# A change to a kernel

A Trainium2 kernel in raw Bass. Each change is traced through the code before it is run; then its result is given, and at the end why.

## The inputs

From the reference program:

~~~python
D_MODEL = 1024
BATCH = 1
SEQ = 512
DEPTH = 2
HEAD_DIM = 64
N_Q_HEADS = 16
N_KV_HEADS = 4
Q_PER_KV = N_Q_HEADS // N_KV_HEADS
WINDOW = 128
BLOCK = 128
ROPE_THETA = 10000.0
ATTN_Q_W = N_Q_HEADS * HEAD_DIM
ATTN_KV_W = N_KV_HEADS * HEAD_DIM
CONV_DIM = D_MODEL
CONV_WIDTH = 31
IN_COLS = ATTN_Q_W + 2 * ATTN_KV_W + 2 * CONV_DIM + 2 * D_MODEL
N_KEYS = 128
N_EXPERTS = N_KEYS * N_KEYS
N_RET_HEADS = 8
D_KEY = 256
HALF_KEY = D_KEY // 2
TOPK_HALF = 16
TOPK = 16
PEER_CHUNK = 128
EPS = 1e-6
NEG_INF = -1e30
kernel_name = "hybrid_swa_conformer_peer_adaln"
_drawn_inputs = setup_inputs
def setup_inputs(seed: int = 0) -> dict:
    key = jax.random.key(seed)
    ks = jax.random.split(key, 24)
    f32 = jnp.float32
    D = D_MODEL
    def nrm(k, shape, scale):
        return jax.random.normal(k, shape, f32) * scale
    x = jax.random.normal(ks[0], (BATCH, SEQ, D), f32)
    c = jax.random.normal(ks[1], (BATCH, D), f32)
    offset = jax.random.randint(ks[2], (BATCH, 1), 0, 1024, dtype=jnp.int32)
    positions = (jnp.arange(SEQ, dtype=jnp.int32)[None, :] + offset).astype(jnp.int32)
    return {
        "x": x,
        "c": c,
        "positions": positions,
        "ada_w": nrm(ks[3], (DEPTH, D, 6 * D), 0.5 * D ** -0.5),
        "ada_b": nrm(ks[4], (DEPTH, 6 * D), 0.01),
        "norm_mix_g": 1.0 + nrm(ks[5], (DEPTH, D), 0.05),
        "w_in": nrm(ks[6], (DEPTH, D, IN_COLS), D ** -0.5),
        "q_norm_g": 1.0 + nrm(ks[7], (DEPTH, HEAD_DIM), 0.05),
        "k_norm_g": 1.0 + nrm(ks[8], (DEPTH, HEAD_DIM), 0.05),
        "attn_sinks": nrm(ks[9], (DEPTH, N_Q_HEADS), 0.5),
        "w_o_attn": nrm(ks[10], (DEPTH, ATTN_Q_W, D), ATTN_Q_W ** -0.5),
        "conv_w": nrm(ks[11], (DEPTH, CONV_WIDTH, CONV_DIM), CONV_WIDTH ** -0.5),
        "conv_b": nrm(ks[12], (DEPTH, CONV_DIM), 0.01),
        "conv_ln_g": 1.0 + nrm(ks[13], (DEPTH, CONV_DIM), 0.05),
        "conv_ln_b": nrm(ks[14], (DEPTH, CONV_DIM), 0.01),
        "w_o_conv": nrm(ks[15], (DEPTH, CONV_DIM, D), CONV_DIM ** -0.5),
        "w_out": nrm(ks[16], (DEPTH, D, D), D ** -0.5),
        "norm_ffn_g": 1.0 + nrm(ks[17], (DEPTH, D), 0.05),
        "peer_w_query": nrm(ks[18], (DEPTH, D, N_RET_HEADS * D_KEY), D ** -0.5),
        "peer_sub_keys": nrm(ks[19], (DEPTH, N_RET_HEADS, 2, N_KEYS, HALF_KEY), HALF_KEY ** -0.5),
        "peer_u": nrm(ks[20], (DEPTH, N_EXPERTS, D), D ** -0.5),
        "peer_v": nrm(ks[21], (DEPTH, N_EXPERTS, D), 0.5),
    }
def setup_inputs(seed=0):
    import zlib
    import numpy as np
    out = dict(_drawn_inputs(seed))
    spreads = {}
    factors = {'ada_b': 3.225,
     'norm_mix_g': 3.809,
     'q_norm_g': 8.0,
     'k_norm_g': 8.0,
     'attn_sinks': 8.0,
     'conv_b': 8.0,
     'conv_ln_g': 3.986,
     'conv_ln_b': 8.0}
    for name, (base, spread) in spreads.items():
        noise = np.random.default_rng([zlib.crc32(name.encode()), seed]).standard_normal(out[name].shape)
        drawn = base * np.exp(spread * noise) if base else spread * noise
        out[name] = __import__('jax').numpy.asarray(drawn.astype(out[name].dtype))
    for name, factor in factors.items():
        out[name] = (out[name] * factor).astype(out[name].dtype)
    return out
~~~

## The kernel

This version passes the check below. Parts that the changes do not touch are left out, as marked.

~~~python
from contextlib import ExitStack
import numpy as np
import concourse.bass as bass
from concourse import mybir
F32 = mybir.dt.float32
F32R = mybir.dt.float32r
F16 = mybir.dt.float16
U32 = mybir.dt.uint32
I32 = mybir.dt.int32
ALU = mybir.AluOpType
ACT = mybir.ActivationFunctionType
AX = mybir.AxisListType.X
P = 128
DEPTH, D, T = 2, 1024, 512
C = D // P
HEAD, NKV, R = 64, 4, 4
NB = T // P
TAPS = 31
PAD = TAPS - 1
NKEYS = 128
RH, TOPK = 8, 16
EPS = 1e-6
LOWEST = -3.0e38
EARLY = 2
FIRST_GATES = 4
ND = T - P
NBD = NB - 1
# ... lines 28 to 43 stand in the diff
LN_STEPS = 2 * C
PAIRS = ((0, 3, TOPK), (3, TOPK, 4))
CAND = sum((a1 - a0) * b for a0, a1, b in PAIRS)
ROW4 = PAIRS[1][0] * TOPK // 4 - PAIRS[1][0]
DOTS_FIRST, DOTS_BY_GROUP = 4, 114
GATE_UP = 32768.0
TOP_STEPS = RH * 45 + NB * 64 + 5
I_K, I_V, I_Q = 2 * EARLY, 2 * EARLY + 2, 2 * EARLY + 4
I_GLU = I_Q + C - 2 * EARLY
I_AG = 28
I_AO = I_AG + FIRST_GATES
I_AP = I_AO + FIRST_GATES
I_CG = 44
I_CP = I_CG + 2 * FIRST_GATES
I_OUT = 60
I_QRY = 68
I_U = 84
I_W = I_U + NKEYS
NT = I_W + NKEYS
# ... lines 63 to 65 left out
O_CB = O_CW + C * TAPS
# ... lines 67 to 93 left out
def group_tile(g):
    return C_FIRST + g * C_TILES // GROUPS
K_ID, K_MEAN, K_BLK, K_PERM, K_IOTA, K_MASK, K_INV, K_EPS, K_EPSK, K_EPSQ = 0, 128, 256, 384, 512, 640, 896, 897, 898, 899
NCON = 900
MAGIC = 12582912.0
PI = float(np.float32(3.1415925))
TP1 = 6.28125
TP2 = float(np.float32(0.00193500518798828125))
TP3 = float(2 * np.pi - TP1 - TP2)
def constants():
# ... lines 104 to 108 left out
    half = HEAD // 2
    for m in range(P):
        if m % HEAD < half:
            con[m + half, K_PERM + m] = -1.0
        else:
            con[m - half, K_PERM + m] = 1.0
# ... lines 115 to 119 left out
    con[:, K_INV] = inv[k % half]
# ... lines 121 to 124 left out
def build_trunk(nc, stream, u_rows, ada, params_d, keys_d, con_d, x_d, c_d, pos_d, c_scr, g_scr, out_d):
    with ExitStack() as ctx:
# ... lines 127 to 146 left out
        raw = keep("raw", [P, 4, C, P])
        w_lo = at("w_lo", raw_base, [P, 4, C, P], F32R)
        w_hi = keep("w_hi", [P, 4, C, P], F32R)
# ... lines 150 to 157 left out
        spare = keep("spare", [P, 32])
# ... lines 159 to 175 left out
        KB = 1024
# ... lines 177 to 199 left out
        S_ring = at("S_ring", base, [P, 8, NB, NKEYS])
        qk = at("qk", base + 16 * KB, [P, 4, T])
        v16 = at("v16", base + 24 * KB, [P, NB, 2 * RH, TOPK])
        i16 = at("i16", base + 28 * KB, [P, NB, 2 * RH, TOPK], U32)
        eq = at("eq", base + 32 * KB, [P, 2, RH, TOPK, TOPK], F16)
        cand = at("cand", base + 40 * KB, [P, RH, CAND])
        small = base + 48 * KB
        i16h = at("i16h", small, [P, 2, RH, TOPK], F16)
        places = at("places", small + 512, [P, TOPK], F16)
        ab_two = at("ab_two", base + 44 * KB, [P, 2, RH * TOPK, 2], F16)
        t16 = at("t16", base + 45 * KB, [P, NB, RH, TOPK])
        p16 = at("p16", small + 1536, [P, RH, TOPK], U32)
        shifted = at("shifted", small + 2048, [P, 3, RH * TOPK], U32)
        parts = at("parts", small + 3584, [P, 3, RH * TOPK])
        abf = at("abf", small + 5120, [P, 2, RH * TOPK])
        line4 = at("line4", small + 6144, [P, RH * TOPK])
        esum = at("esum", base + 47 * KB, [P, 2, NB, RH])
        row_no = at("row_no", small + 6784, [P, 2, P])
        routed = at("routed", small + 8192, [P, NB, 3, RH * TOPK])
# ... lines 219 to 227 left out
        stage = at("stage", base, [P, 2, NKEYS, HALF])
        keys = at("keys", base + 74 * KB, [P, 2 * RH, NKEYS])
# ... lines 230 to 241 left out
        gbuf = at("gbuf", sq_base, [P, SLOTS, D])
# ... lines 243 to 250 left out
        iota = con[:, K_IOTA:K_IOTA + P]
        loaded = [sem(f"tile_loaded{s}") for s in range(4)]
        hi_done = sem("hi_done")
        lo_done = sem("lo_done")
# ... lines 255 to 350 left out
        ids_in = sem("ids_in")
        row_in = [sem(f"row_in{s}") for s in range(SLOTS)]
        row_used = sem("row_used")
# ... lines 354 to 361 left out
        def _(sp):
            sp.dma_start(pos_i[:], pos_d.broadcast_to([P, T])).then_inc(rope_in, 16)
            sp.dma_start(con[:], con_d).then_inc(rope_in, 16)
            sp.dma_start(cact[:], c_d.broadcast_to([P, D])).then_inc(c_in, 16)
            for n in range(ADA_1):
# ... lines 367 to 369 left out
                if n == 14:
                    for i in range(2):
                        sp.dma_start(raw[:, i], stream[i]).then_inc(loaded[i], 16)
                sp.dma_start(rows0[:, n], ada[n]).then_inc(ada_in[n // 4] if n < 14 else last_rows, 16)
            sp.wait_ge(primed, 1)
            with sp.Fori(0, DEPTH) as l:
                def load(s, g):
                    n = sp.snap(g)
                    sp.wait_ge(tile_done, n + 1)
                    sp.dma_start(raw[:, s], stream[n]).then_inc(loaded[s], 16)
# ... lines 380 to 395 left out
                for i in range(52, I_U):
# ... lines 397 to 399 left out
                with sp.Fori(I_U // 4, (I_U + U_ROUTE) // 4 + 1) as r:
# ... lines 401 to 408 left out
                for u in range(U_ROUTE + 4, NKEYS + 4):
                    load(u % 4, l * NT + I_U + u)
                    for hb in range(STORED):
                        part = u - 4 - group_tile((hb + 1) * HALF_GROUPS - 1) - 1
                        if 0 <= part < PARTS:
                            cols = slice(PART * part, PART * part + PART)
                            sp.wait_ge(c_ev, l * 2 * GROUPS + 2 * HALF_GROUPS * (hb + 1) + 4)
                            sp.dma_start(c_scr[hb, :, cols], stage[:, hb % 2, cols]).then_inc(c_st, 16)
                    if u >= NKEYS:
                        load_cg(u - NKEYS, u - NKEYS, l * (NKEYS + 4) + u - NKEYS + 1)
                for j in (4, 5):
                    load_cg(j % 4, j, l * (NKEYS + 4) + j + 1)
                def w_loads(r, k0=0, k1=32, rows=True):
                    for k in range(k0, k1):
                        load(k % 4, l * NT + I_W + 32 * r + k + 4)
                        if 32 * r + k + 6 < NKEYS if k1 < 32 else True:
                            load_cg((k + 2) % 4, 32 * r + k + 6, l * (NKEYS + 4) + 32 * r + k + 7)
# ... lines 426 to 430 left out
                    load_rows(n, l * ADA_ALL + ADA_ALL + n, l * ADA_ALL + ADA_ALL + n - 2)
                w_loads(0, 1)
                with sp.Fori(1, 3) as r:
                    w_loads(r)
                w_loads(3, 0, 28, False)
                load(0, l * NT + NT)
                load(1, l * NT + NT + 1)
            for c in range(C):
                sp.wait_ge(x_upd, DEPTH * C + c + 1)
                sp.dma_start(out_d[:, c], xT[:, c]).then_inc(out_st, 16)
            sp.wait_ge(out_st, 16 * C)
        @block.gpsimd
        def _(pool):
            nc.gpsimd.memset(spare[:, 20:21], 0.0).then_inc(room, 1)
            nc.gpsimd.memset(spare[:, 15:20], 0.0).then_inc(lo_done, 4)
            pool.wait_ge(lo_done, 4)
            with pool.Fori(0, DEPTH) as l:
# ... lines 448 to 457 stand in the diff
                pool.wait_ge(lo_done, l * NT + I_QRY + 4)
                nc.gpsimd.tensor_tensor(spare[:, 15:16], spare[:, 17:18], spare[:, 18:19], ALU.add)
                with pool.Fori(I_QRY // 4, I_U // 4) as r:
                    for s in range(4):
                        low(s, l * NT + 4 * r + s)
                def gather(n):
                    table, ids, k = (u_rows, ids_u, n) if n < P else (v_rows, ids_v, n - P)
# ... lines 465 to 477 stand in the diff
                    nc.gpsimd.tensor_tensor(spare[:, 16:17], spare[:, 17:18], spare[:, 18:19], ALU.add).then_inc(room, 1)
                    gather(n)
        @block.tensor
        def _(pe):
            pe.wait_ge(rope_in, 32)
            def token_sums(b, squares, first, last):
                for tt in range(NB):
                    mm = nc.tensor.matmul(ps[:, b, 2 * tt:2 * tt + 2], squares[:, tt * P:(tt + 1) * P],
                                          mean[:, 0:2], start=first and tt == 0, stop=last and tt == NB - 1)
                return mm
            for c in range(C):
                pe.wait_ge(sqx_done, c + 1)
                mm = token_sums(0, x_squares[:, c], c == 0, c == C - 1)
            mm.then_inc(sqx_used, 1)
            with pe.Fori(0, DEPTH) as l:
                def read_no(i):
                    return l * (NE // 2) + i // 2 + 2
                def product(s, g, e, hi, lo, ready=None, chunks=None, t0=0):
# ... lines 496 to 499 left out
                    pe.wait_ge(lo_done, g + 5)
                    for c in range(C):
                        wh, wl = w_hi[:, s, c], w_lo[:, s, c]
# ... lines 503 to 508 left out
                def first_pair(i, hi, lo, highs, chunks):
                    for q in range(2):
                        pe.wait_ge(bank_read[q], l * (NE // 2) + i // 2 + 1)
                    pe.wait_ge(lo_done, l * NT + i + 6)
                    for c in range(C):
                        pe.wait_ge(highs[0], highs[1] + c + 1)
                        for q in range(2):
                            nc.tensor.matmul(ps[:, q], w_hi[:, (i + q) % 4, c], hi[:, c], start=c == 0, stop=False)
                            nc.tensor.matmul(ps[:, q], w_lo[:, (i + q) % 4, c], hi[:, c], start=False, stop=False)
                        pe.wait_ge(chunks[0], chunks[1] + c + 1)
                        for q in range(2):
                            mm = nc.tensor.matmul(ps[:, q], w_hi[:, (i + q) % 4, c], lo[:, c], start=False, stop=c == C - 1)
# ... lines 521 to 529 left out
                def spread(b, k):
                    for tt in range(NB):
                        pe.wait_ge(diag_done, NB * k + tt + 1)
                        mm = nc.tensor.matmul(ps[:, b, tt * P:(tt + 1) * P], mean, rstd[:, tt * P:(tt + 1) * P],
# ... lines 534 to 556 left out
                def scores(u):
# ... lines 558 to 565 left out
                    for q in range(2):
                        for half in range(2):
                            rows64 = slice(half * HEAD, (half + 1) * HEAD)
                            mm = nc.tensor.matmul(ps[:, 2 + half, q * 256 + own(n):q * 256 + 256],
# ... lines 570 to 586 left out
                def values(u):
# ... lines 588 to 592 left out
                    for kb in range(int(n == 0), 2):
                        pe.wait_ge(p_ev, l * 2 * UNITS + 2 * u + kb + 1)
                        for half in range(2):
                            head = (2 * p + half) * HEAD
                            mm = nc.tensor.matmul(ps[half * HEAD:(half + 1) * HEAD, 6, 0:2 * P], vn[:, n + kb, head:head + HEAD],
                                                  pT[:, kb, 2 * half:2 * half + 2].rearrange("k r q -> k (r q)"),
# ... lines 599 to 668 left out
                def half_scores(hp):
# ... lines 670 to 674 left out
                    for tt in range(NB):
                        mm = nc.tensor.matmul(ps[:, 2 + hp % 4, tt * P:(tt + 1) * P], qk[:, hp % 4, tt * P:(tt + 1) * P],
# ... lines 677 to 680 left out
                for i in range(I_QRY + 2, I_U):
                    proj(i, h_hi, h_lo)
                    half_scores(i - 1 - I_QRY)
                half_scores(I_U - 1 - I_QRY)
# ... lines 685 to 690 left out
                def u_tiles(u0, n):
                    with pe.Fori(0, n // 4) as r:
                        for s in range(4):
                            product(s, l * NT + I_U + u0 + 4 * r + s,
                                    l * (NE // 2) + (I_U + u0) // 2 + 2 * r + s // 2 + 1, h_hi, h_lo, t0=P)
                def u_tile(u):
                    product(u % 4, l * NT + I_U + u, l * (NE // 2) + (I_U + u) // 2 + 1, h_hi, h_lo, t0=P)
# ... lines 698 to 709 left out
                u_tiles(0, U_ROUTE)
                g = 0
                for u in range(U_ROUTE, NKEYS):
                    u_tile(u)
                    if u == U_ROUTE + 2:
                        pe.wait_ge(rt_ready, l + 1)
                        for tt in range(1, NB):
                            for k in range(3):
                                mm = nc.tensor.transpose(ps[:, 2 + tt, k * P:(k + 1) * P], routed[:, tt, k], ident)
                            mm.then_inc(rt_tr, 1)
                    while g < GROUPS and group_tile(g) == u:
# ... lines 721 to 723 left out
                def experts(s, j, g, first, last):
                    pe.wait_ge(cf_ready, j + 5)
                    pe.wait_ge(lo_done, g + 5)
                    for c in range(C) if last else W_ORDER:
                        if first and c < 2:
                            pe.wait_ge(bank_read[c], (l + 1) * (NE // 2) + 1)
                        nc.tensor.matmul(ps[:, c, P:T], w_hi[:, s, c], cf_hi[s][:], start=first, stop=False)
                        nc.tensor.matmul(ps[:, c, P:T], w_hi[:, s, c], cf_lo[s][:], start=False, stop=False)
                        mm = nc.tensor.matmul(ps[:, c, P:T], w_lo[:, s, c], cf_hi[s][:], start=False, stop=last)
                        if last:
                            if c == C - 1:
                                mm.then_inc(tile_done, 1)
                            if c == 0:
                                pe.wait_ge(row_used, (l + 1) * 2 * P + 4)
# ... lines 738 to 743 left out
                for s in range(4):
                    experts(s, l * NKEYS + s, l * NT + I_W + s, s == 0, False)
                with pe.Fori(1, NKEYS // 4 - 1) as r:
                    for s in range(4):
                        experts(s, l * NKEYS + 4 * r + s, l * NT + I_W + 4 * r + s, False, False)
                for s in range(4):
                    j = NKEYS - 4 + s
                    experts(s, l * NKEYS + j, l * NT + I_W + j, False, s == 3)
# ... lines 752 to 759 left out
        def _(act):
# ... lines 761 to 767 left out
            def root_table():
                nc.scalar.activation(spare[:, 30:31], eps, ACT.Sqrt)
# ... lines 770 to 776 left out
            for i in range(2):
                act.wait_ge(loaded[i], 16)
                nc.scalar.copy(w_hi[:, i], raw[:, i]).then_inc(hi_done, 1)
            with act.Fori(0, DEPTH) as l:
                def read_no(i):
                    return l * (NE // 2) + i // 2 + 2
                def high(s, g):
                    nc.scalar.copy(w_hi[:, s], raw[:, s]).then_inc(hi_done, 1)
# ... lines 785 to 826 left out
                def normalise(u):
                    sc = scores_sb[u % 2][:, :, own(unit(u)[0]):]
                    act.wait_ge(a_den, 3 * (l * UNITS + u) + 3)
                    for r in range(R):
                        ins = nc.scalar.mul(sc[:, r], sc[:, r], st[:, u % 2, 5, r:r + 1])
                    ins.then_inc(a_nrm, 1)
# ... lines 833 to 983 left out
                def u_tile(u):
                    high_at(I_U + u + 2)
                    b = u % 2
                    act.wait_ge(g_st[b], (l * (NKEYS // 2) + u // 2) * 16 + 16)
                    act.wait_ge(tile_done, l * NT + I_U + u + 5)
                    nc.scalar.activation(g_out[:, b], ps[:, b, 0:ND], ACT.Gelu).then_inc(bank_read[b], 1)
                    act.wait_ge(bank_read[b], read_no(I_U + u))
# ... lines 991 to 996 left out
                nc.scalar.activation(t16[:], t16[:], ACT.Exp).then_inc(g_exp, 1)
# ... lines 998 to 1016 left out
                def coef_high(s, r):
                    act.wait_ge(tile_done, l * NT + I_W + 4 * r + s + 1)
                    act.wait_ge(cg_free, l * (NKEYS + 4) + 4 * r + s + 5)
                    nc.scalar.copy(cf_hi[s][:], coef[:, s % 2]).then_inc(cf_hid, 1)
                coef_high(0, 0)
                act.wait_ge(row_used, l * 2 * P + P + 4)
                nc.scalar.activation(a_sp[:], a_sp[:], ACT.Gelu).then_inc(a_gelu, 1)
                for b in range(2):
                    act.wait_ge(g_st[b], (l + 1) * (NKEYS // 2 * 16) + 16)
# ... lines 1026 to 1042 left out
        def _(dve):
            starts = [(bank_read[0], 1), (bank_read[1], 1), (g_st[0], 16), (g_st[1], 16), (tile_done, 4),
                      (c_mm, 4), (c_ev, 4), (cf_ready, 4), (c_st, 64), (row_used, 4), (ada_in[3], 32), (mod_step, 1), (mod_add, 1), (x_upd, C), (primed, 1)]
            for n, (counter, start) in enumerate(starts):
                nc.vector.memset(spare[:, n:n + 1], 0.0).then_inc(counter, start)
            dve.wait_ge(rope_in, 32)
            nc.vector.tensor_copy(numbers[:], iota.rearrange("k (n o) -> k n o", o=1).broadcast_to([P, P, 2])).then_inc(numbered, 1)
            steps = [0]
            def step(ins):
                steps[0] += 1
                ins.then_inc(rope_step, 1)
                dve.wait_ge(rope_step, steps[0])
            step(nc.vector.tensor_copy(ang[:], pos_i[:]))
            step(nc.vector.tensor_scalar(ang[:], ang[:], con[:, K_INV:K_INV + 1], None, ALU.mult))
            for k in range(2):
                if k == 1:
                    dve.wait_ge(rope_sin, 2)
                step(nc.vector.tensor_scalar(turn[:], ang[:], 1 / (2 * np.pi), 0.25 * k, ALU.mult, ALU.add))
                step(nc.vector.tensor_scalar(turn[:], turn[:], MAGIC, None, ALU.add))
                step(nc.vector.tensor_scalar(turns[:], turn[:], MAGIC, None, ALU.subtract))
                step(nc.vector.scalar_tensor_tensor(out=turn[:], in0=turns[:], scalar=-TP1, in1=ang[:],
                                                    op0=ALU.mult, op1=ALU.add))
                step(nc.vector.scalar_tensor_tensor(out=turn[:], in0=turns[:], scalar=-TP2, in1=turn[:],
                                                    op0=ALU.mult, op1=ALU.add))
                step(nc.vector.scalar_tensor_tensor(out=turn[:], in0=turns[:], scalar=-TP3, in1=turn[:],
                                                    op0=ALU.mult, op1=ALU.add))
                step(nc.vector.tensor_scalar(turn[:], turn[:], 0.5 * np.pi * k, None, ALU.add))
                nc.vector.tensor_scalar(turn[:], turn[:], PI, -PI, ALU.min, ALU.max).then_inc(rope_sin, 1)
            def modulate(row, total):
                nc.vector.tensor_tensor_reduce(out=row, in0=row, in1=cact[:], scale=1.0, scalar=0.0,
                                               op0=ALU.mult, op1=ALU.add, accum_out=total).then_inc(mod_step, 1)
# ... lines 1074 to 1085 left out
            def first_low(i):
                dve.wait_ge(hi_done, i + 1)
                nc.vector.tensor_tensor(w_lo[:, i], raw[:, i], w_hi[:, i].bitcast(F32), ALU.subtract).then_inc(lo_done, 1)
# ... lines 1089 to 1101 left out
            def prepare(layer_no):
# ... lines 1103 to 1108 left out
                nc.vector.scalar_tensor_tensor(out=gs[:, 0], in0=md[:, C:2 * C], scalar=1.0, in1=lp[:, 0:C],
                                               op0=ALU.add, op1=ALU.mult).then_inc(lay, 1)
            prepare(0)
            dve.wait_ge(x_in, 16)
            with dve.Fori(0, DEPTH) as l:
                def w_low(i):
                    dve.wait_ge(hi_done, l * NT + i + 1)
                    nc.vector.tensor_tensor(w_lo[:, i % 4], raw[:, i % 4], w_hi[:, i % 4].bitcast(F32),
                                            ALU.subtract).then_inc(lo_done, 1)
                def inverse_roots(k):
# ... lines 1119 to 1121 left out
                    for tt in range(NB):
                        nc.vector.tensor_scalar(rstd[:, tt * P:(tt + 1) * P], ident, rs[:, 2 * tt:2 * tt + 1], None,
                                                ALU.mult).then_inc(diag_done, 1)
                def norm(w):
                    n = 2 * l + w
                    def h_low(c):
                        dve.wait_ge(hhi_done, n * C + c + 1)
                        nc.vector.tensor_tensor(h_lo[:, c], hs[:, c % 2], h_hi[:, c].bitcast(F32),
                                                ALU.subtract).then_inc(h_ready, 1)
                    inverse_roots(2 * l + w)
                    dve.wait_ge(rs_wide, 2 * l + w + 1)
                    for c in range(C):
                        if c >= 2:
                            dve.wait_ge(hs_done, n * C + c - 1)
                        nc.vector.tensor_tensor(hx[:, c % 2], xT[:, c], ps[:, 7 - w], ALU.mult).then_inc(hx_done, 1)
# ... lines 1137 to 1144 left out
                def key_scale(k):
# ... lines 1146 to 1149 left out
                    nc.vector.tensor_tensor(qg[:, k], qg[:, k], hs[:, k], ALU.mult).then_inc(qn, 1)
                def roped(k):
# ... lines 1152 to 1155 left out
                    nc.vector.tensor_tensor(q_dst(k), qg[:, k % 2], cosT[:], ALU.mult).then_inc(qcos, 1)
                    dve.wait_ge(rot, l * 10 + k + 1)
                    nc.vector.tensor_tensor(sg[:, k % 2], ps[:, 4 + 2 * (k % 2)], sinT[:], ALU.mult).then_inc(qa, 1)
# ... lines 1159 to 1168 left out
                def gated(c):
# ... lines 1170 to 1172 left out
                    nc.vector.tensor_tensor(uT[:, c, PAD:PAD + T], ps[:, 1], sg[:, c % 2],
                                            ALU.mult).then_inc(bank_read[1], 1)
                tapped = [0]
                def taps(count):
                    for nth in range(tapped[0], min(tapped[0] + count, C * TAPS)):
                        c, k = 2 * (nth // (2 * TAPS)) + nth % 2, nth // 2 % TAPS
                        weight = lp[:, O_CW + TAPS * c + k:O_CW + TAPS * c + k + 1]
                        if k == 0:
                            dve.wait_ge(pad0, l + 1)
                            dve.wait_ge(bank_read[1], read_no(gate_tile(c) + 1))
                            ins = nc.vector.tensor_scalar(yT[:, c], uT[:, c, 0:T], weight, lp[:, O_CB + c:O_CB + c + 1],
                                                          ALU.mult, ALU.add)
                        else:
                            dve.wait_ge(conv_step, l * C * TAPS + nth - 1)
                            ins = nc.vector.scalar_tensor_tensor(out=yT[:, c], in0=uT[:, c, k:k + T], scalar=weight,
                                                                 in1=yT[:, c], op0=ALU.mult, op1=ALU.add)
                        ins.then_inc(conv_step, 1)
                    tapped[0] = min(tapped[0] + count, C * TAPS)
                def masked(u):
# ... lines 1192 to 1203 left out
                    nc.vector.memset(spare[:, 0:1], 0.0)
                    for s in range(R):
                        half, q = s // 2, s % 2
                        col = 2 * R * n + 2 * (2 * pair + q) + half
                        ins = nc.vector.tensor_tensor_reduce(
                            out=sc[:, s], in0=ps[:, 2 + half, q * 256 + own(n):q * 256 + 256], in1=mask,
                            scale=rq[:, p, col:col + 1], scalar=LOWEST, op0=ALU.add, op1=ALU.max,
                            accum_out=sm[:, 0, s:s + 1])
                    ins.then_inc(s_msk, 1)
# ... lines 1213 to 1215 left out
                    nc.vector.tensor_tensor(two(sm[:, 3]), sink, two(sm[:, 5]), ALU.subtract).then_inc(a_den, 1)
                    nc.vector.tensor_scalar(sm[:, 1], sm[:, 5], -1.0, None, ALU.mult).then_inc(a_neg, 1)
# ... lines 1218 to 1223 left out
                def attended_low(u):
# ... lines 1225 to 1228 left out
                    nc.vector.tensor_tensor(o_lo[dst], ps[:, 6, 0:2 * P].rearrange("f (r q) -> f r q", r=2),
                                            o_hi[dst].bitcast(F32), ALU.subtract).then_inc(o_lod, 1)
# ... lines 1231 to 1265 left out
                def attn_gated(m, tile, gate):
                    dve.wait_ge(tile_done, l * NT + tile + 5)
                    nc.vector.tensor_tensor(qT[:, m], ps[:, tile % 2], gate, ALU.mult).then_inc(bank_read[tile % 2], 1)
# ... lines 1269 to 1282 left out
                for c in range(C):
                    nc.vector.tensor_tensor(yT[:, c], yT[:, c], ps[:, 7], ALU.subtract).then_inc(ln_step, 1)
# ... lines 1285 to 1297 left out
                def conv_low(c):
                    dve.wait_ge(ln_hi, l * C + c + 1)
                    nc.vector.tensor_tensor(n_lo[:, c], hs[:, c % 2], n_hi[:, c].bitcast(F32),
                                            ALU.subtract).then_inc(ln_lo, 1)
                for c in range(C):
                    if c >= 2:
                        dve.wait_ge(ln_silu, l * C + c - 1)
                    nc.vector.tensor_tensor(hx[:, c % 2], yT[:, c], rstd[:], ALU.mult).then_inc(ln_step, 1)
# ... lines 1306 to 1308 left out
                for m in range(C):
# ... lines 1310 to 1326 left out
                    nc.vector.tensor_tensor(hx[:, m % 2], ps[:, b], gate, ALU.mult).then_inc(bank_read[b], 1)
# ... lines 1328 to 1331 left out
                    nc.vector.tensor_tensor(o_lo[:, m], hx[:, m % 2], o_hi[:, m].bitcast(F32),
                                            ALU.subtract).then_inc(mrg_lo, 1)
# ... lines 1334 to 1343 left out
                for c in range(C):
                    i = I_OUT + c
                    if c == C - 1:
                        add_square(C - 2)
                    if i + 2 < I_QRY:
                        w_low(i + 2)
                    dve.wait_ge(tile_done, l * NT + i + 5)
                    nc.vector.scalar_tensor_tensor(out=xT[:, c], in0=ps[:, c % 2], scalar=md[:, 2 * C + c:2 * C + c + 1],
                                                   in1=xT[:, c], op0=ALU.mult, op1=ALU.add).then_inc(bank_read[c % 2], 1)
                    middle_rows(i)
                    for k in ADDED.get(c, ()):
                        add_square(k)
                    if i == I_OUT + 4:
                        dve.wait_ge(mod_step, l * ADA_ALL + 5 * C + 1)
                        nc.vector.tensor_tensor(md[:, 3 * C:5 * C], md[:, 3 * C:5 * C], lp[:, O_AB + 3 * C:O_AB + 5 * C],
                                                ALU.add).then_inc(mod_sum, 1)
                        dve.wait_ge(mod_sum, 4 * l + 3)
                        nc.vector.scalar_tensor_tensor(out=gs[:, 1], in0=md[:, 4 * C:5 * C], scalar=1.0, in1=lp[:, C:2 * C],
                                                       op0=ALU.add, op1=ALU.mult).then_inc(lay, 1)
# ... lines 1363 to 1371 stand in the diff
                    mark(nc.vector.memset(spare[:, 0:1], 0.0))
                def dot():
                    n, k = dots[0], dots[0] % SLOTS
                    dots[0] += 1
                    dve.wait_ge(row_in[k], (l * (2 * P // SLOTS) + n // SLOTS + 1) * 16)
                    row = gbuf[:, k].rearrange("t (c d) -> t c d", c=C)
# ... lines 1378 to 1396 stand in the diff
                in_pairs = numbers[:].rearrange("k (o n) b -> k o n b", o=1)
                for b in range(RH):
                    dve.wait_ge(r_ev, l * 16 + 2 * b + 2)
                    guard()
                    top16([(v16[:, tt, hp], i16[:, tt, hp], S_ring[:, hp % 8, tt])
                           for hp in (2 * b, 2 * b + 1) for tt in range(NB)])
                    settle()
                    nc.vector.memset(spare[:, 21 + b:22 + b], 0.0).then_inc(s_read, 1)
                    middle_rows(I_QRY + 2 * b + 2)
# ... lines 1406 to 1411 stand in the diff
                    for a0, a1, nb in PAIRS:
                        n = (a1 - a0) * nb
                        mark(nc.vector.tensor_tensor(
# ... lines 1415 to 1433 stand in the diff
                                                   t16[:].rearrange("t b h k -> t (b h) k")[:, :, 0:1]))
                        settle()
# ... lines 1436 to 1474 stand in the diff
                                                            in1=routed[:, 0, 1], op0=ALU.mult, op1=ALU.add))
                        mark(nc.vector.scalar_tensor_tensor(out=row_no[:, 1], in0=routed[:, 0, 1], scalar=float(P),
                                                            in1=routed[:, 0, 0], op0=ALU.mult, op1=ALU.add))
                        settle()
                        nc.vector.tensor_scalar(ids_v[:], row_no[:, 1], lp[:, O_VB:O_VB + 1], None, ALU.add)
                        nc.vector.tensor_scalar(ids_u[:], row_no[:, 0], lp[:, O_UB:O_UB + 1], None,
                                                ALU.add).then_inc(ids_in, 1)
                dve.wait_ge(g_exp, 2 * l + 2)
                mark(nc.vector.tensor_reduce(esum[:, 1].rearrange("t b h -> t (b h)"), t16[:].rearrange("t b h k -> t (b h) k"),
                                             AX, ALU.add))
                settle()
                mark(nc.vector.reciprocal(esum[:, 0], esum[:, 1]))
                settle()
                for t0, t1, gates in ((1, NB, routed[:, 1:NB, 2]), (0, 1, g_sp[:].rearrange("t (o n) -> t o n", o=1))):
                    ins = nc.vector.tensor_tensor(gates.rearrange("t b (h k) -> t b h k", h=RH), t16[:, t0:t1],
                                                  esum[:, 0, t0:t1].rearrange("t b (h o) -> t b h o", o=1)
                                                  .broadcast_to([P, t1 - t0, RH, TOPK]), ALU.mult)
# ... lines 1492 to 1512 stand in the diff
                    nc.vector.tensor_scalar(gate_hi[:, cols], gate, GATE_UP, None, ALU.mult).then_inc(gate_high, 1)
                    nc.vector.tensor_copy(ij[:, :, cols], ps[:, 2 + tt, 0:2 * P].rearrange("k (c t) -> k c t", c=2))
                    dve.wait_ge(gate_high, l * NBD + tt)
                    nc.vector.scalar_tensor_tensor(out=gate_lo[:, cols], in0=gate, scalar=GATE_UP, in1=gate_hi[:, cols],
                                                   op0=ALU.mult, op1=ALU.subtract).then_inc(rt_ev, 1)
                dve.wait_ge(rt_ev, (l + 1) * NBD)
                cube = [P, GROUP // 2, NKEYS, 2]
# ... lines 1520 to 1528 stand in the diff
                    nc.vector.tensor_tensor(one_i[:, g % 2], in_pairs.broadcast_to(cube), spread_out(ij[:, 0], g), ALU.is_equal)
                    dve.wait_ge(j_done, l * GROUPS + g + 1)
                    nc.vector.tensor_tensor(gated_hi[:, g % 2], one_j[:, g % 2], spread_out(gate_hi, g), ALU.mult)
                    nc.vector.tensor_tensor(gated_lo[:, g % 2], one_j[:, g % 2], spread_out(gate_lo, g),
# ... lines 1533 to 1541 stand in the diff
                def weigh(k, r):
                    at_k = dve.snap(4 * r + k)
                    dve.wait_ge(row_in[k % 4], (l * (2 * P // SLOTS) + P // SLOTS + r + k // 4 + 1) * 16)
                    dve.wait_ge(row_used, l * 2 * P + P + 4 * r + k + 4)
                    nc.vector.scalar_tensor_tensor(out=y_sp[:], in0=gbuf[:, k % 4], scalar=a_sp[:, bass.ds(at_k, 1)],
                                                   in1=y_sp[:], op0=ALU.mult, op1=ALU.add).then_inc(row_used, 1)
                def mix(k, r):
                    dve.wait_ge(cf_ready, l * NKEYS + 4 * r + k + 3)
                    dve.wait_ge(cg_in[k % 4], (l * (NKEYS // 4) + r + k // 4) * 32 + 32)
                    j = dve.snap(4 * r + k)
                    nc.vector.tensor_tensor(coef[:, k % 2, 0:NS], cg[:, k % 4, 0:NS], cg[:, k % 4, NS:2 * NS], ALU.mult)
                    nc.vector.tensor_tensor(coef[:, k % 2, NS:].rearrange("i (b t) -> i b t", b=2), stage[:, :, bass.ds(j, 1)].rearrange("i b o t -> i (b o) t"),
                                            cg[:, k % 4, 2 * NS:].rearrange("i (b t) -> i b t", b=2), ALU.mult).then_inc(cg_free, 1)
                def mixed_low(k, r):
                    dve.wait_ge(cf_hid, l * NKEYS + 4 * r + k + 1)
                    nc.vector.tensor_tensor(cf_lo[k % 4][:], coef[:, k % 2], cf_hi[k % 4][:].bitcast(F32),
                                            ALU.subtract).then_inc(cf_ready, 1)
                def weight_low(k, r):
                    dve.wait_ge(hi_done, l * NT + I_W + 4 * r + k + 1)
                    nc.vector.tensor_tensor(w_lo[:, k % 4], raw[:, k % 4], w_hi[:, k % 4].bitcast(F32),
                                            ALU.subtract).then_inc(lo_done, 1)
# ... lines 1563 to 1576 left out
                nc.vector.tensor_tensor(a_sp[:], a_sp[:], g_sp[:], ALU.mult).then_inc(a_coef, 1)
                dve.wait_ge(y_zero, l + 1)
                dve.wait_ge(a_coef, l + 1)
                nc.vector.memset(spare[:, 0:1], 0.0)
# ... lines 1581 to 1607 left out
                for c in range(C):
                    dve.wait_ge(y_tr, l * C + c + 1)
                    nc.vector.scalar_tensor_tensor(out=xT[:, c], in0=ps[:, c], scalar=md[:, 5 * C + c:5 * C + c + 1],
                                                   in1=xT[:, c], op0=ALU.mult, op1=ALU.add).then_inc(x_upd, 1)
# ... lines 1612 to 1615 left out
def kernel(**inputs):
# ... lines 1617 to 1622 left out
    for l in range(DEPTH):
# ... lines 1624 to 1630 left out
        tiles += [glu[:2 * EARLY], lay_tiles(k), lay_tiles(v), lay_tiles(q[:, qcols]), glu[2 * EARLY:],
# ... lines 1632 to 1634 left out
                  a["peer_u"][l].reshape(P, NKEYS, C, P).transpose(1, 3, 2, 0),
                  a["peer_v"][l].reshape(P, NKEYS, C, P).transpose(1, 0, 2, 3)]
    stream = np.concatenate(tiles + [tiles[0][:2]])
    chunked = lambda x: x.reshape(DEPTH, -1, P).transpose(2, 0, 1)
    rows = lambda x: np.broadcast_to(x[None], (P,) + x.shape)
    params = np.concatenate([
# ... lines 1641 to 1645 left out
        np.broadcast_to(np.float32([[P * NKEYS * l, P * (NT * l + I_W)] for l in range(DEPTH)]), (P, DEPTH, 2))], axis=2)
    ada = a["ada_w"].transpose(0, 2, 1).reshape(DEPTH * ADA_ALL, P, C, P)
    arrays = {
        "stream": stream,
        "u_rows": a["peer_u"].reshape(DEPTH * P * NKEYS, D),
        "ada": np.concatenate([ada, ada[:ADA_1]]).reshape(-1, P, D),
        "params_in": params,
        "sub_keys": a["peer_sub_keys"].reshape(DEPTH, 2 * RH, NKEYS, P).transpose(0, 3, 1, 2),
# ... lines 1654 to 1661 left out
    c_scr = nc.dram_tensor("c_scratch", (STORED, P, NKEYS, HALF), F32).ap()
    g_scr = nc.dram_tensor("gelu_scratch", (NKEYS, P, ND), F32).ap()
# ... lines 1664 to 1668 left out
~~~

## The check

Each version is built for the chip and then run in the instruction-level simulator with its race detector on. The run must end, and the outputs must be finite and agree with the reference within bounds. A version can fail by a data race, a semaphore race, a deadlock, NaN or inf, wrong values, a read of memory that it has not written, or a refusal by the build. The simulator fills memory that was never written with NaN and refuses most reads of bytes that still belong to an earlier tile. The race detector takes semaphore waits and drains, with what follows from them, as order. Queue order serves between TensorE's matmuls and transposes, except in the row-tile case below; on another engine it does not order a compute instruction's write after an earlier compute instruction's read, whatever the distance. It also counts as data races, when nothing orders them, two engines on one PSUM bank and 32-partition quadrant, reads included; two matmuls from different row tiles of one tiling mode into one bank and quadrant; and two Pool instructions in which different Q7 cores both read or both write the same 16 partitions, the cores being counted from each operand's start partition. A wait on an engine's compute instruction covers its earlier compute instructions. Most reads of SBUF or PSUM bytes last written under another tensor's name are refused, padding included.

## Change 1, to the kernel above

~~~diff
--- before.py
+++ after.py
@@ -28,16 +28,17 @@
 GROUP = 8
 GROUPS = ND // GROUP
 U_ROUTE = 28
-C_FIRST, C_TILES = 31, 87
+U_POOL = 4
+LOW_EVERY = 3000
+C_FIRST, C_TILES = 33, 85
 HALF = 64
 HALF_GROUPS = HALF // GROUP
 STORED = ND // HALF - 2
 NS = STORED * HALF
 PARTS = 8
 PART = NKEYS // PARTS
-EXP_TILE = 24
+EXP_TILE = 27
 SLOTS = 4
-GATHER_TILE = 12
 ADA_ALL = 6 * C
 ADA_1 = 2 * C
 ADA_2 = 6 * C
@@ -448,10 +449,8 @@
                 def low(s, g):
                     high = pool.snap(g + 1)
                     pool.wait_ge(hi_done, high)
-                    for c in range(0, C, 2):
-                        part = nc.gpsimd.tensor_tensor(w_lo[:, s, c:c + 2], raw[:, s, c:c + 2],
-                                                       w_hi[:, s, c:c + 2].bitcast(F32), ALU.subtract)
-                    part.then_inc(lo_done, 1)
+                    nc.gpsimd.tensor_tensor(w_lo[:, s], raw[:, s], w_hi[:, s].bitcast(F32),
+                                            ALU.subtract).then_inc(lo_done, 1)
                 pool.wait_ge(hhi_done, 2 * l * C + 1)
                 nc.gpsimd.tensor_tensor(spare[:, 19:20], spare[:, 17:18], spare[:, 18:19], ALU.add)
                 nc.gpsimd.memset(uT[:, :, 0:PAD], 0.0).then_inc(pad0, 1)
@@ -465,13 +464,13 @@
                     nc.gpsimd.indirect_dma_start(
                         out=gbuf[:, n % SLOTS], out_offset=None, in_=table,
                         in_offset=bass.IndirectOffsetOnAxis(ap=ids[:, k:k + 1], axis=0)).then_inc(row_in[n % SLOTS], 16)
-                for u in range(U_ROUTE):
-                    if u == GATHER_TILE:
-                        pool.wait_ge(ids_in, l + 1)
-                        pool.wait_ge(row_used, l * 2 * P + SLOTS)
+                for u in range(U_POOL):
                     low(u % 4, l * NT + I_U + u)
-                    if GATHER_TILE <= u < GATHER_TILE + SLOTS:
-                        gather(u - GATHER_TILE)
+                pool.wait_ge(ids_in, l + 1)
+                pool.wait_ge(row_used, l * 2 * P + SLOTS)
+                nc.gpsimd.tensor_tensor(spare[:, 14:15], spare[:, 17:18], spare[:, 18:19], ALU.add)
+                for n in range(SLOTS):
+                    gather(n)
                 for n in range(SLOTS, 2 * P):
                     pool.wait_ge(room, l * (2 * P - SLOTS) + n - SLOTS + 1)
                     pool.wait_ge(row_used, l * 2 * P + n + 1)
@@ -1363,9 +1362,21 @@
                 norm(1)
                 count = [0]
                 dots = [0]
-                def mark(ins):
+                lows = [U_POOL]
+                spent = [LOW_EVERY]
+                def u_low():
+                    u = lows[0]
+                    lows[0] += 1
+                    dve.wait_ge(hi_done, l * NT + I_U + u + 1)
+                    nc.vector.tensor_tensor(w_lo[:, u % 4], raw[:, u % 4], w_hi[:, u % 4].bitcast(F32),
+                                            ALU.subtract).then_inc(lo_done, 1)
+                def mark(ins, ns=0):
                     count[0] += 1
                     ins.then_inc(top_step, 1)
+                    spent[0] += ns
+                    if ns and spent[0] >= LOW_EVERY:
+                        spent[0] -= LOW_EVERY
+                        u_low()
                 def settle():
                     dve.wait_ge(top_step, l * TOP_STEPS + count[0])
                 def guard():
@@ -1378,19 +1389,19 @@
                     nc.vector.tensor_tensor_reduce(out=row, in0=row, in1=h_tok[:, :, 0:P], scale=1.0, scalar=0.0,
                                                    op0=ALU.mult, op1=ALU.add,
                                                    accum_out=a_sp[:, n:n + 1]).then_inc(row_used, 1)
-                def top16(segments, last_read=None):
+                def top16(segments, ns=0):
                     def found(r8):
                         for vals, ids, src in segments:
-                            mark(nc.vector.max(vals[:, 8 * r8:8 * r8 + 8], src))
+                            mark(nc.vector.max(vals[:, 8 * r8:8 * r8 + 8], src), ns)
                         settle()
                         guard()
                         for vals, ids, src in segments:
-                            mark(nc.vector.max_index(ids[:, 8 * r8:8 * r8 + 8], vals[:, 8 * r8:8 * r8 + 8], src))
+                            mark(nc.vector.max_index(ids[:, 8 * r8:8 * r8 + 8], vals[:, 8 * r8:8 * r8 + 8], src), ns)
                     found(0)
                     settle()
                     guard()
                     for vals, ids, src in segments:
-                        mark(nc.vector.match_replace(src, vals[:, 0:8], src, LOWEST))
+                        mark(nc.vector.match_replace(src, vals[:, 0:8], src, LOWEST), ns)
                     settle()
                     guard()
                     found(1)
@@ -1406,6 +1417,8 @@
                 dve.wait_ge(mod_step, l * ADA_ALL + ADA_ALL + 1)
                 nc.vector.tensor_tensor(md[:, 5 * C:6 * C], md[:, 5 * C:6 * C], lp[:, O_AB + 5 * C:O_AB + 6 * C],
                                         ALU.add).then_inc(mod_sum, 1)
+                dve.wait_ge(lo_done, l * NT + I_U + U_POOL + 4)
+                nc.vector.memset(spare[:, 0:1], 0.0)
                 for tt in range(NB):
                     v4 = v16[:, tt].rearrange("t (h p) k -> t h p k", p=2)
                     c0 = 0
@@ -1415,19 +1428,19 @@
                             cand[:, :, c0:c0 + n].rearrange("t h (a b) -> t h a b", b=nb),
                             v4[:, :, 0, a0:a1].rearrange("t h (k o) -> t h k o", o=1).broadcast_to([P, RH, a1 - a0, nb]),
                             v4[:, :, 1, 0:nb].rearrange("t h (o k) -> t h o k", o=1).broadcast_to([P, RH, a1 - a0, nb]),
-                            ALU.add))
+                            ALU.add), 500)
                         c0 += n
                     mark(nc.vector.tensor_copy(i16h[:].rearrange("t p h k -> t h p k"),
-                                               i16[:, tt].rearrange("t (h p) k -> t h p k", p=2)))
-                    mark(nc.vector.tensor_copy(places[:], iota[:, 0:TOPK]))
+                                               i16[:, tt].rearrange("t (h p) k -> t h p k", p=2)), 350)
+                    mark(nc.vector.tensor_copy(places[:], iota[:, 0:TOPK]), 100)
                     settle()
                     guard()
-                    top16([(t16[:, tt, h], p16[:, h], cand[:, h]) for h in range(RH)])
+                    top16([(t16[:, tt, h], p16[:, h], cand[:, h]) for h in range(RH)], 210)
                     settle()
                     pos = p16[:].rearrange("t h k -> t (h k)")
-                    mark(nc.vector.tensor_scalar(shifted[:, 0], pos, 4, None, ALU.logical_shift_right))
-                    mark(nc.vector.tensor_scalar(shifted[:, 1], pos, 2, None, ALU.logical_shift_right))
-                    mark(nc.vector.tensor_copy(parts[:, 2], pos))
+                    mark(nc.vector.tensor_scalar(shifted[:, 0], pos, 4, None, ALU.logical_shift_right), 200)
+                    mark(nc.vector.tensor_scalar(shifted[:, 1], pos, 2, None, ALU.logical_shift_right), 200)
+                    mark(nc.vector.tensor_copy(parts[:, 2], pos), 250)
                     settle()
                     if tt == NB - 1:
                         mark(nc.vector.tensor_copy(esum[:, 0].rearrange("t b (h o) -> t (b h) o", o=1),
@@ -1436,39 +1449,39 @@
                         nc.vector.tensor_tensor(t16[:].rearrange("t b h k -> t (b h) k"), t16[:].rearrange("t b h k -> t (b h) k"),
                                                 esum[:, 0].rearrange("t b (h o) -> t (b h) o", o=1)
                                                 .broadcast_to([P, NB * RH, TOPK]), ALU.subtract).then_inc(g_exp, 1)
-                    mark(nc.vector.tensor_copy(parts[:, 0:2], shifted[:, 0:2]))
+                    mark(nc.vector.tensor_copy(parts[:, 0:2], shifted[:, 0:2]), 350)
                     settle()
                     mark(nc.vector.scalar_tensor_tensor(out=abf[:, 0], in0=parts[:, 1], scalar=float(ROW4), in1=parts[:, 0],
-                                                        op0=ALU.subtract, op1=ALU.max))
+                                                        op0=ALU.subtract, op1=ALU.max), 300)
                     settle()
-                    mark(nc.vector.tensor_scalar(line4[:], abf[:, 0], 4.0, float(4 * ROW4), ALU.mult, ALU.add))
+                    mark(nc.vector.tensor_scalar(line4[:], abf[:, 0], 4.0, float(4 * ROW4), ALU.mult, ALU.add), 300)
                     settle()
                     mark(nc.vector.scalar_tensor_tensor(out=line4[:], in0=abf[:, 0], scalar=float(TOPK), in1=line4[:],
-                                                        op0=ALU.mult, op1=ALU.min))
+                                                        op0=ALU.mult, op1=ALU.min), 300)
                     settle()
-                    mark(nc.vector.tensor_tensor(abf[:, 1], parts[:, 2], line4[:], ALU.subtract))
+                    mark(nc.vector.tensor_tensor(abf[:, 1], parts[:, 2], line4[:], ALU.subtract), 300)
                     settle()
                     mark(nc.vector.tensor_copy(ab_two[:], abf[:].rearrange("t p (k o) -> t p k o", o=1)
-                                               .broadcast_to([P, 2, RH * TOPK, 2])))
+                                               .broadcast_to([P, 2, RH * TOPK, 2])), 600)
                     settle()
                     n = 2 * RH * TOPK
                     mark(nc.vector.tensor_tensor(
                         eq[:].rearrange("t p h k (a b) -> t (p h k) a b", b=2),
                         ab_two[:].rearrange("t p k (o b) -> t (p k) o b", o=1).broadcast_to([P, n, TOPK // 2, 2]),
                         places[:].rearrange("t (o a b) -> t o a b", o=1, b=2).broadcast_to([P, n, TOPK // 2, 2]),
-                        ALU.is_equal))
+                        ALU.is_equal), 2250)
                     settle()
                     e3 = eq[:].rearrange("t p h k a -> t (p h) k a")
                     mark(nc.vector.tensor_tensor(
                         e3, e3, i16h[:].rearrange("t p h (o a) -> t (p h) o a", o=1).broadcast_to([P, 2 * RH, TOPK, TOPK]),
-                        ALU.mult))
+                        ALU.mult), 2250)
                     settle()
                     e2 = eq[:].rearrange("t p h k a -> t (p h k) a")
                     for half in (8, 4, 2):
-                        mark(nc.vector.tensor_tensor(e2[:, :, 0:half], e2[:, :, 0:half], e2[:, :, half:2 * half], ALU.add))
+                        mark(nc.vector.tensor_tensor(e2[:, :, 0:half], e2[:, :, 0:half], e2[:, :, half:2 * half], ALU.add), 150 * half)
                         settle()
                     mark(nc.vector.tensor_tensor(routed[:, tt, 0:2].rearrange("t p (k o) -> t (p k) o", o=1),
-                                                 e2[:, :, 0:1], e2[:, :, 1:2], ALU.add))
+                                                 e2[:, :, 0:1], e2[:, :, 1:2], ALU.add), 400)
                     settle()
                     if tt == 0:
                         mark(nc.vector.scalar_tensor_tensor(out=row_no[:, 0], in0=routed[:, 0, 0], scalar=float(NKEYS),
@@ -1492,21 +1505,13 @@
                     if t0:
                         ins.then_inc(rt_ready, 1)
                 assert count[0] == TOP_STEPS, count[0]
-                def u_low(u):
-                    dve.wait_ge(hi_done, l * NT + I_U + u + 1)
-                    nc.vector.tensor_tensor(w_lo[:, u % 4], raw[:, u % 4], w_hi[:, u % 4].bitcast(F32),
-                                            ALU.subtract).then_inc(lo_done, 1)
-                dve.wait_ge(lo_done, l * NT + I_U + U_ROUTE + 4)
-                u_low(U_ROUTE)
-                u_low(U_ROUTE + 1)
-                u_low(U_ROUTE + 2)
-                lows = U_ROUTE + 3
+                while lows[0] < U_ROUTE + 3:
+                    u_low()
                 dve.wait_ge(h_ev, 2 * l + 2)
                 for n in range(DOTS_FIRST):
                     dot()
                     if n == 1:
-                        u_low(lows)
-                        lows += 1
+                        u_low()
                 for tt in range(1, NB):
                     dve.wait_ge(rt_tr, l * NBD + tt)
                     cols, gate = slice(P * (tt - 1), P * tt), ps[:, 2 + tt, 2 * P:3 * P]
@@ -1520,9 +1525,8 @@
                 def spread_out(x, g):
                     return x[:, GROUP * g:GROUP * (g + 1)].rearrange("k (a o b) -> k a o b", o=1, b=2).broadcast_to(cube)
                 for g in range(GROUPS):
-                    while lows <= min(group_tile(g) + 1, NKEYS - 1):
-                        u_low(lows)
-                        lows += 1
+                    while lows[0] <= min(group_tile(g) + 1, NKEYS - 1):
+                        u_low()
                     dve.wait_ge(c_mm, l * 2 * GROUPS + 2 * g + 2)
                     nc.vector.tensor_tensor(one_j[:, g % 2], in_pairs.broadcast_to(cube), spread_out(ij[:, 1], g),
                                             ALU.is_equal).then_inc(j_done, 1)
@@ -1533,9 +1537,8 @@
                                             ALU.mult).then_inc(lr_done, 1)
                     while dots[0] < DOTS_FIRST + (g + 1) * DOTS_BY_GROUP // GROUPS:
                         dot()
-                while lows < NKEYS:
-                    u_low(lows)
-                    lows += 1
+                while lows[0] < NKEYS:
+                    u_low()
                     dot()
                 while dots[0] < P:
                     dot()
~~~

### Trace

1. Hunks in order.
- Constants: U_POOL=4, LOW_EVERY=3000, C_FIRST/C_TILES 31/87 to 33/85, EXP_TILE 24 to 27, GATHER_TILE removed.
- Pool `low`: four subtracts become one over w_lo/raw/w_hi slot s, then lo_done.
- Pool U part: lows only for u 0..3, then waits on ids_in and row_used, a write of spare[14], and four gathers into gbuf.
- DVE: `lows`, `spent`, `u_low`, and `mark(ins, ns)`, which may emit a low.
- `top16` takes ns.
- DVE: wait on lo_done and a memset of spare[0] before the tt loop; ns values inside it.
- DVE: old `u_low` and its wait removed; loops use lows[0].

2. Pool `low`. `w_lo[:, s]`, `raw[:, s]` and `w_hi[:, s]` are each [128, 8, 128], all starting at partition 0, the shape DVE already takes in `w_low`. GpSimd reads and writes SBUF only here. Each Q7 core keeps its own 16 partitions. The one increment stands on the one instruction. The operands are legal.

3. Number of lows from the tt loop. Per tt: candidates 2*500, then 350 and 100, giving 1450. `top16` has 8 segments: 16+8+16=40 marks at 210, 8400. Shifts add 650, for a running sum of 10500. Then 350+300+300+300+300+600=2150, 2250+2250=4500, 150*(8+4+2)=2100, and 400. The total is 19650. Four trips give 78600, plus the initial 3000: 81600, so 27 lows, since no ns exceeds 3000. They are u=4..30, leaving lows[0]=31=U_ROUTE+3. The `while lows[0] < U_ROUTE + 3` loop emits nothing. Marks with ns=0 skip the branch. `u_low` does not touch top_step, and no mark was added or removed, so TOP_STEPS still holds.

4. Does lo_done have two unordered incrementers? Pool does U tiles 0..3; after them lo_done is l*NT+84+4+4. DVE first runs `dve.wait_ge(lo_done, l * NT + I_U + U_POOL + 4)`, exactly that value, and only then increments. PE waits g+5: for u=3 that is l*NT+92, met by Pool's last; for u=4 it is 93, met by DVE's first. For l=1 Pool again waits `lo_done, l*NT+I_QRY+4` before its query lows. Every handover is ordered.

5. Can that DVE wait block for ever? Pool low(3) wants hi_done of tile 3, which ACT makes in `u_tile(1)` through `high_at(I_U + u + 2)`. Before it comes u_tile(0), which wants PE tile 0, hence Pool's low(0). PE product 0 wants h_lo and lo_done. DVE's own inputs to these (norm, s_read memsets, middle rows) precede the wait in program order. The printed lines form no cycle.

6. First DVE low, u=4: spent starts at 3000, so the first cand mark emits it. It waits hi_done for tile 4. `high` for tile 4 is issued at ACT u_tile(2), after its load; SP's `load` waits tile_done n+1, with start 4, meaning tile n-4=0 is finished. So PE's reads of w_lo[0], w_hi[0] and Pool's reads of raw[0] precede DVE's write of w_lo[0]: tile_done, loaded, hi_done form the chain. Overwriting raw[0] with tile 8 wants tile 4 done, and PE tile 4 waited for DVE's low. A middle trip, u=17, slot 1, is the same with tile 13. No race on the ring.

7. Is there a cycle through g_exp? ACT runs the Exp of t16 around tile EXP_TILE and must have DVE's subtract at tt=3 first. At that point the accumulated charge is 3*19650+10500+3000=72450, so 24 lows precede it, u=4..27. The last wants hi_done of tile 27, made at the head of ACT u_tile(25). With the Exp placed after u_tile(26), highs reach tile 28. The old value 24 would have stopped at 25 and hung; 27 does not. The lines that use EXP_TILE (991 to 996) are left out; at 27, the Exp standing directly before or after u_tile(27) is harmless only if that tile needs no later low. Tile 27 has its low before the subtract as well, so both positions end.

8. After the subtract, lows 28, 29, 30 come. Low 30 wants high(30) from ACT u_tile(28), which follows the Exp and tile 27; the Exp wants only g_exp, already given. Slot 2 wants tile 26 done, whose low is given. PE waits `rt_ready` after tile 30, and low 30 lies before the gates multiply that increments rt_ready. No loop closes.

9. DVE next: the dots, with u_low(31) at n==1. high(31) comes at ACT u_tile(29), independent of rt_tr. Pool gathers the four rows after ids_in, which DVE gave at tt=0, so dot's row_in is met. Then rt_tr waits: PE transposes after tile 30, already possible.

10. Groups. g=0: tile 33, so lows 32, 33, 34. high(34) comes at ACT u_tile(32), after tile 31, whose low is given; PE has not reached the group-0 wait, which stands after product 33. g=1: 33+1=34, low 35; high(35) at u_tile(33), done. g=47: 33+83=116, lows to 117, as before. The step is at least 1, so no group is skipped and PE's equality test fires each time. The tail has u=118..127, ten lows with ten dots: 4+114+10=128=P. The count fits.

11. SP stores use group_tile too. hb=0: group 7 is tile 45, u=50..57; hb=1: 59, 64..71; hb=2: 73, 78..85; hb=3: 87, 92..99. Reuse of stage half 0 begins at group 16, tile 61, after 57; half 1 at group 24, tile 75, after 71; then 89 after 85, and 103 after 99. At u=50 SP waits for c_ev of group 7, made near tile 45, while tile 49 is already loaded. All 32 stores are still emitted.

12. Gathers moved. Do they now reach gbuf while its bytes belong to something else? gbuf sits at sq_base; the rest of that region's map is left out. The old order had hi_done of tile 12 first. Now ids_in covers all earlier DVE work. At ids_in in trip 0, charge 19650+3000=22650 means 7 lows, u=4..10, so DVE waited hi_done of tile 10, hence tile 6 done. PE's pre-U work on squares is behind that by queue order, as is ACT's. In layer 1 `row_used, l*2P+SLOTS` is 260, all earlier dots and weighs. As ACT makes high 10 after its gelu of tile 7, the difference is tiles 8 and 9 for the first gather, and up to tile 12 for the fourth; in the printed lines it involves products, high and low parts, gelu and its stores.

13. New Pool write spare[:, 14:15]. The `starts` list has 15 entries, so DVE memsets column 14 with primed. ids_in is a later DVE increment, and a wait on it covers that memset. Columns 17, 18 were memset by Pool and awaited. Nothing printed reads column 14. The next layer's write there comes after Pool's waits on `room`, which its own later writes of spare[16] raise, and these cover the earlier write. The DVE memset of spare[0] writes a scratch column only DVE uses.

14. GATHER_TILE has no other printed use; whether a left-out line names it cannot be seen.

15. Weighing: no fault is met. The riskiest new access is DVE's write of w_lo[:, u % 4] during routing, closed by `dve.wait_ge(hi_done, l * NT + I_U + u + 1)`; the riskiest order, g_exp against hi_done, closes with 24 lows against highs to 28. The remaining risk is in unseen overlays and the lines around the Exp. The forecast is a pass.

Verdict before the run: it passes the check (chance of passing: 85 in 100).

### Result

The version passed the check. It also gave the right result on a Trainium2 chip.

## Why change 1 passed

A near version deadlocked:

~~~text
DeadlockException: Deadlock detected!
simulate(): machine quiescent with 14 timeline(s) still parked — deadlock:
  Core 0: ACT waits for DVE, DVE waits for ACT.
  The program has branches, so an instruction said to be still to come may never run.
  Core 0: ACT is stuck at I-15511 (Activation, kernel.py:996): g_exp (Sem186) is 0 and must be >= 1. DVE I-21013 (TensorTensor, kernel.py:1449) would add 1, but comes 25 instructions after I-20978, where DVE is stuck; 1 more instruction woul
~~~

From that version to this one:

~~~diff
--- before.py
+++ after.py
@@ -31,5 +31,5 @@
 U_POOL = 4
 LOW_EVERY = 3000
-C_FIRST, C_TILES = 31, 87
+C_FIRST, C_TILES = 33, 85
 HALF = 64
 HALF_GROUPS = HALF // GROUP
@@ -38,5 +38,5 @@
 PARTS = 8
 PART = NKEYS // PARTS
-EXP_TILE = 24
+EXP_TILE = 27
 SLOTS = 4
 ADA_ALL = 6 * C
~~~

The place most easily broken is the two-way wait between ACT and DVE. ACT makes each U tile's high part, from tile 2 on, at the head of `def u_tile(u)` by `high_at(I_U + u + 2)`, and its Exp of `t16` waits for `g_exp`. DVE now reaches its g_exp subtract only after the lows that `mark` has emitted. The charge there is 3000 + 3·19650 + 10500 = 72450, so 24 lows, u = 4 to 27. Each first waits `dve.wait_ge(hi_done, l * NT + I_U + u + 1)`. High 27 is made at the head of ACT's tile 25.

`EXP_TILE = 27` keeps this right: whether the Exp stands before or after tile 27, highs reach 28 or more. With `EXP_TILE = 24` and the Exp before tile 24, highs end at 25. The near run shows it: ACT is stuck with g_exp 0, which must be 1, and DVE is stuck 25 instructions before the TensorTensor that would add it. The stuck wait is likely low 26, emitted when the charge passes 69000, in the last `top16`. The message does not name the tile.

The rule comes from the code and the message: each engine's queue stops at an unmet wait, and the two waits close a cycle. `C_FIRST` and `C_TILES` changed together with it; no run separates them, and the blocked subtract comes before the group loop.

The trace in hindsight. The forecast was right. Step 7 decided it: 24 lows before the subtract against highs up to 28, and it stated that 24 "would have stopped at 25 and hung", which the near version's run bears out. Recounted: 19650 per trip, 81600 in all, 27 lows, `lows[0]` ending at 31; last group at tile 116; 4 + 114 + 10 = 128 dots. Step 7 left the Exp's position open and tested both, since those lines are left out; the near version's stop fits the Exp standing before its tile. Steps 12 and 14 rested on the left-out overlay map and on left-out uses of `GATHER_TILE`; the pass settles both for the checker, and the run on the chip gave the right values.

To carry over. When work that waits on another engine is spread through a routine, count how many such waits fall before each signal that the other engine itself awaits, and compare that with how far the other engine has got at its own wait.
